# A change to a kernel

A Trainium2 kernel in raw Bass. Each change is traced through the code before it is run; then its result is given, and at the end why.

## The inputs

From the reference program:

~~~python
D_MODEL = 1024
BATCH = 1
SEQ = 1024
DEPTH = 1
ATTN_HEADS = 4
HEAD_DIM = 64
V_DIM = 2 * HEAD_DIM
ATTN_WIDTH = ATTN_HEADS * V_DIM
QK_WIDTH = ATTN_HEADS * 2 * HEAD_DIM
POOL_WINDOWS = (2, 4, 8, 16)
POOL_GROUPS = len(POOL_WINDOWS)
POOL_GROUP_DIM = 128
POOL_WIDTH = POOL_GROUPS * POOL_GROUP_DIM
N_BRANCHES = 2
GATE_WIDTH = N_BRANCHES * D_MODEL
IN_COLS = 2 * QK_WIDTH + ATTN_WIDTH + POOL_WIDTH + GATE_WIDTH
D_FF = 4 * D_MODEL
BLOCK_Q = 128
EPS = 1e-6
NEG_BIG = -1e30
kernel_name = "hybrid_diffattn_pool_gated_block"
_drawn_inputs = setup_inputs
def setup_inputs(seed: int = 0) -> dict:
    key = jax.random.key(seed)
    ks = jax.random.split(key, 20)
    f = jnp.float32
    nrm = lambda k, shape, s: jax.random.normal(k, shape, f) * s
    return {
        "x": jax.random.normal(ks[0], (BATCH, SEQ, D_MODEL), f),
        "norm1_g": 1.0 + nrm(ks[1], (DEPTH, D_MODEL), 0.1),
        "w_in": nrm(ks[2], (DEPTH, D_MODEL, IN_COLS), D_MODEL ** -0.5),
        "b_gate": nrm(ks[3], (DEPTH, GATE_WIDTH), 0.1),
        "q_norm_g": 1.0 + nrm(ks[4], (DEPTH, HEAD_DIM), 0.1),
        "k_norm_g": 1.0 + nrm(ks[5], (DEPTH, HEAD_DIM), 0.1),
        "lam_params": nrm(ks[6], (DEPTH, 4, HEAD_DIM), 0.1),
        "subln_g": 1.0 + nrm(ks[7], (DEPTH, V_DIM), 0.1),
        "pool_w": nrm(ks[8], (DEPTH, POOL_GROUPS, POOL_GROUP_DIM, POOL_GROUP_DIM), POOL_GROUP_DIM ** -0.5),
        "pool_scale": 1.0 + nrm(ks[9], (DEPTH, POOL_WIDTH), 0.1),
        "w_up_attn": nrm(ks[10], (DEPTH, ATTN_WIDTH, D_MODEL), ATTN_WIDTH ** -0.5),
        "w_up_pool": nrm(ks[11], (DEPTH, POOL_WIDTH, D_MODEL), POOL_WIDTH ** -0.5),
        "w_o": nrm(ks[12], (DEPTH, D_MODEL, D_MODEL), D_MODEL ** -0.5),
        "norm2_g": 1.0 + nrm(ks[13], (DEPTH, D_MODEL), 0.1),
        "w_mlp_in": nrm(ks[14], (DEPTH, D_MODEL, D_FF), D_MODEL ** -0.5),
        "w_mlp_out": nrm(ks[15], (DEPTH, D_FF, D_MODEL), D_FF ** -0.5),
    }
def setup_inputs(seed=0):
    import zlib
    import numpy as np
    out = dict(_drawn_inputs(seed))
    spreads = {}
    factors = {}
    for name, (base, spread) in spreads.items():
        noise = np.random.default_rng([zlib.crc32(name.encode()), seed]).standard_normal(out[name].shape)
        drawn = base * np.exp(spread * noise) if base else spread * noise
        out[name] = __import__('jax').numpy.asarray(drawn.astype(out[name].dtype))
    for name, factor in factors.items():
        out[name] = (out[name] * factor).astype(out[name].dtype)
    return out
~~~

## The kernel

This version passes the check below. Parts that the changes do not touch are left out, as marked.

~~~python
from contextlib import ExitStack
import concourse.bass as bass
from concourse import mybir
F32 = mybir.dt.float32
F32R = mybir.dt.float32r
ALU = mybir.AluOpType
ACT = mybir.ActivationFunctionType
AX = mybir.AxisListType
P = 128
KB = 1024
def trunk_layer(nc, x, norm1_g, w_in, b_gate, q_norm_g, k_norm_g, lam_params, subln_g,
                pool_w, pool_scale, w_up_attn, w_up_pool, w_o, norm2_g, w_mlp_in, w_mlp_out, y):
    _, SEQ, D = x.shape
    HEAD = q_norm_g.shape[1]
    VDIM = subln_g.shape[1]
    HEADS = w_up_attn.shape[1] // VDIM
    GROUPS = pool_w.shape[1]
# ... lines 18 to 22 left out
    T = SEQ // P
    KD = D // P
# ... lines 25 to 27 left out
    QK_COLS = HEADS * 2 * HEAD
    K0, V0 = QK_COLS, 2 * QK_COLS
    X0 = V0 + HEADS * VDIM
    G0 = X0 + GROUPS * P
    HALVES = (slice(0, HT), slice(HT, SEQ))
    ALL = slice(None)
    x_rows = x.rearrange("b (t p) d -> (b t) p d", p=P)
    y_rows = y.rearrange("b (t p) d -> (b t) p d", p=P)
    w_in_v = w_in.rearrange("l (k p) c -> (l p) k c", p=P)
# ... lines 37 to 42 left out
    with ExitStack() as ctx:
        BASE = 1152
        arena_used = []
        def at(name, kb, shape, dt=F32):
            off = BASE + int(kb * KB)
            size = 4
            for n in shape[1:]:
                size *= n
            arena_used.append(off + size)
            return nc.alloc_sbuf_tensor_at(name, shape, dt, offset=off)
        def both(name, kb, shape, apart):
            return (at(name + "_hi", kb, shape, F32R), at(name + "_lo", kb + apart, shape, F32R))
        featT = both("featT", 0, [P, KD, SEQ], 32)
        attnT = both("attnT", 64, [P, HEADS, SEQ], 16)
        h_row = [at(f"h_row{i}", 68 + 4 * i, [P, D]) for i in range(2)]
        g1_row = at("g1_row", 76, [P, D])
# ... lines 59 to 71 stand in the diff
        o_sum = [at(f"o_sum{i}", 212.5 + 0.5 * i, [P, P]) for i in range(2)]
        o_square = at("o_square", 213.5, [P, P])
        attn_norm = [at(f"attn_norm{i}", 214 + 0.5 * i, [P, P]) for i in range(2)]
        mixT = both("mixT", 96, [P, GROUPS, SEQ], 16)
# ... lines 76 to 81 left out
        LOW, HIGH = slice(0, HT), slice(HT, SEQ)
        GP = 2 * D // (2 * P)
        QG4 = KD // 2
        TOP, BOTTOM = slice(0, QG4), slice(QG4, KD)
# ... lines 86 to 134 left out
        o_raw = [[at(f"o_raw{i}_{j}", kb, [P, 4, HT]) for j, kb in enumerate(places)] for i, places in enumerate(O_PLACES)]
        o_lo = [[at(f"o_lo{i}_{j}", kb, [P, 4, HT], F32R) for j, kb in enumerate(places)] for i, places in enumerate(O_PLACES)]
        o11_lo = at("o11_lo", 184, [P, 4, HT], F32R)
        o22_lo = at("o22_lo", 208, [P, 4, HT], F32R)
        p7_acc = at("p7_acc", 208, [P, QN, HT])
# ... lines 140 to 145 stand in the diff
        BLOCK = 1024
        raw = [at(f"raw{i}", 192 + 4 * i, [P, BLOCK]) for i in range(4)]
        slot_hi = at("slot_hi", 160, [P, 4, BLOCK], F32R)
        slot_lo = at("slot_lo", 176, [P, 4, BLOCK], F32R)
        more_hi = at("more_hi", 64, [P, 4, BLOCK], F32R)
        more_lo = at("more_lo", 80, [P, 4, BLOCK], F32R)
        slots = [(slot_hi[:, i], slot_lo[:, i]) for i in range(4)]
        slots += [(more_hi[:, i], more_lo[:, i]) for i in range(4)]
        ident = at("ident", 216, [P, P])
        mask = at("mask", 217, [P, P])
        N_ROWS = 2 * D // P + GROUPS + 3
        vec_rows = at("vec_rows", 218, [N_ROWS, P])
# ... lines 158 to 164 left out
        neg_half, lam_sum, lam_exp, neg_lam, k_scale, sub_scale = sm(0, 4), sm(4, 2), sm(6, 2), sm(8), sm(9), sm(10)
# ... lines 166 to 178 left out
        bank = ctx.enter_context(nc.psum_tensor("bank", [P, 8, 512], F32))
        PROJ, TA, TB, OUT = 4, 5, 6, 7
        sems = {}
        def sem(name):
            sems[name] = ctx.enter_context(nc.semaphore(name))
            return sems[name]
        passed = sem("passed")
        raw_in = [sem(f"raw_in{i}") for i in range(4)]
        x_in = [sem(f"x_in{i}") for i in range(4)]
        res_in = [sem(f"res_in{i}") for i in range(3)]
        res_out = [sem(f"res_out{i}") for i in range(3)]
        pair_in = [sem(f"pair_in{i}") for i in range(2)]
        u_out = [sem(f"u_out{i}") for i in range(7)]
        acc_in = [sem(f"acc_in{i}") for i in range(2)]
# ... lines 193 to 202 stand in the diff
         ta_full, ta_hi, ta_free, tb_full, tb_hi, tb_free, score_full, max_ready, exp_ready, recip_ready,
         coef_ready, w_tok_ready, out_full, out_part, out_free, a_squared, a_mean, a_inv, a_scaled,
         a_normed) = (sem(n) for n in (
             "proj_full", "proj_free", "qk_squared", "qk_summed", "qk_mean", "qk_inv", "qk_normed", "v_hi",
             "v_ready", "ta_full", "ta_hi", "ta_free", "tb_full", "tb_hi", "tb_free", "score_full",
             "max_ready", "exp_ready", "recip_ready", "coef_ready", "w_tok_ready", "out_full", "out_part",
             "out_free", "a_squared", "a_mean", "a_inv", "a_scaled", "a_normed"))
        masked = sem("masked")
# ... lines 211 to 230 left out
        def wait(eng, s, value):
            if not isinstance(value, int) or value > 0:
                eng.wait_ge(s, value)
        def apart(eng):
            eng.sem_inc(passed, 1)
        def steps(h):
            return 4 if isinstance(h, int) and h == HEADS else T
        def lagged(h, s, lag):
            there = s < steps(h) and not (isinstance(h, int) and (s < lag if h == 0 else h == HEADS and s >= lag))
            return there, (s - lag) % T, T * h + s - lag, (h if s >= lag else h - 1)
# ... lines 241 to 253 stand in the diff
            return wide_window[g][g % 2] if g in POOL_GROUPS else window[g]
        def first_bank(p, i):
            return PROJ if p == 0 else 2 * ((p - 1) % 2) + i
# ... lines 257 to 283 left out
        def tile_left(r):
# ... lines 285 to 292 left out
                return (a_merged, 2 * (6 + d) + i + 1) if i < 2 else (mix_split, 4 + 2 * d + i - 1)
# ... lines 294 to 300 stand in the diff
            else:
                eng.wait_ge(late_in[p - 6], 16)
        def gate_raw_loaded(eng, p):
            eng.wait_ge(raw_in[0], 16 * (RAW_LOADS[0] + p + 1))
        def up_loaded(eng, u):
            eng.wait_ge(raw_in[u % 2], 16 * (RAW_LOADS[u % 2] + (GP, 1)[u % 2] + u // 2 + 1))
# ... lines 307 to 314 left out
        def k4(ap, n):
            return ap.rearrange("p (k c) -> p k c", k=n)
# ... lines 317 to 353 left out
            return (o11_lo, o22_lo if c == 0 else b[3], o_t3_lo, o_t2_lo, o_t4_lo, b[1], b[2])[i]
# ... lines 355 to 378 stand in the diff
            sp.dma_start(vec_rows[SG:SG + 1, :], subln_g).then_inc(vec_in, 16)
            for r, g in ((QG, q_norm_g), (KG, k_norm_g)):
                for c in range(2):
# ... lines 382 to 398 stand in the diff
                else:
                    sp.wait_ge(first_done, 4 if p == 6 else 8)
                sp.dma_start(late_raw[p - 4][:], gate_cols(2 * p, P)).then_inc(raw_in[2 * p - 7] if p < 6 else late_in[p - 6], 16)
# ... lines 402 to 615 left out
        @block.gpsimd
# ... lines 617 to 629 stand in the diff
                pool.tensor_scalar(ms, ss, 1.0 / n_mean, EPS, ALU.mult, ALU.add).then_inc(mean_sem, 1)
                pool.wait_ge(mean_sem, mean_n)
                pool.tensor_tensor(out, ms, neg_half[:, 0:n], ALU.pow).then_inc(inv_sem, 1)
            def x_inverse(t, squared, mean, inv):
                inverse_root(x_ss[:, t:t + 1], D, x_ms[:, t:t + 1], x_rstd[:, t:t + 1], 1, squared, t + 1, mean, t + 1, inv)
            def output_scale(t, u):
                wait(pool, a_normed, u - 1)
# ... lines 637 to 654 stand in the diff
                    now, into = (xpT[:, g, :] if i == 0 else wide_window[g][(i - 1) % 2]), wide_window[g][i % 2]
                    if i == 0:
                        pool.wait_ge(gate_done, MIXER0 - 1)
                        pool.wait_ge(proj_free, BANK_USES * HEADS)
                    else:
                        pool.wait_ge(wide_step, wide_steps[g] + 2 * i)
                    pool.tensor_copy(into[:, 0:sh], now[:, 0:sh]).then_inc(wide_step, 1)
# ... lines 662 to 684 stand in the diff
                head(h)
            head(HEADS)
# ... lines 687 to 702 left out
        def _(act):
            def split_hi(number, r, loads, slot, used=None, used_n=0, width=BLOCK):
                act.wait_ge(raw_in[r], 16 * loads)
                if used is not None:
                    wait(act, used, used_n)
                nc.scalar.activation(slot[0][:, 0:width], raw[r][:, 0:width], ACT.Copy).then_inc(w_hi, 1)
            def x_square(t):
                act.wait_ge(x_in[t % 4], 16 * (t // 4 + 1))
                wait(act, x_squared, t)
                nc.scalar.activation(square1[:], x_tile[t % 4][:], ACT.Square,
                                     accum_out=x_ss[:, t:t + 1]).then_inc(x_squared, 1)
            def x_hi(t):
                for b in range(2):
                    act.wait_ge(xT_full, 2 * t + b + 1)
                    nc.scalar.activation(featT[0][:, 4 * b:4 * b + 4, t * P:(t + 1) * P],
                                         k4(bank[:, x_bank(t, b), :], 4), ACT.Copy).then_inc(xT_hi, 1)
            def take_projection(h, s):
                there, t, u, _ = lagged(h, s, 0)
# ... lines 721 to 728 stand in the diff
                    act.wait_ge(proj_free, use_of(h, t))
                    wait(act, qk_summed, u)
# ... lines 731 to 740 stand in the diff
                                     accum_out=exp_sum[t % 2][:, c:c + 1]).then_inc(exp_ready, 1)
            def take_pool(use, g, i):
                act.wait_ge(proj_full, use)
                apart(act)
                nc.scalar.activation(xpT[:, bass.ds(g, 1), i * HT:(i + 1) * HT], bank[:, PROJ:PROJ + 1, :],
                                     ACT.Copy).then_inc(proj_free, 1)
            def take_attn(t, of, n):
                act.wait_ge(ta_full, n)
                apart(act)
                nc.scalar.activation(attnT[0][:, bass.ds(of, 1), t * P:(t + 1) * P], bank[:, TA:TA + 1, 0:P],
                                     ACT.Copy, scale=sub_scale).then_inc(ta_hi, 1)
            def head(h, middle=None, late=None, between=None):
                first = isinstance(h, int) and h == 0
# ... lines 754 to 764 stand in the diff
                        wait(act, a_mean, u)
                        wait(act, a_squared, u)
                        nc.scalar.activation(o_square[:], o_sum[t % 2][:], ACT.Square, scale=recip[t % 4][:, 0:1],
                                             accum_out=a_ss).then_inc(a_squared, 1)
                    soft, ts, us, _ = lagged(h, s, 2)
                    there, t, u, _ = lagged(h, s, 3)
# ... lines 771 to 809 left out
                    there, t, u, _ = lagged(h, s, 3)
                    if there:
                        act.wait_ge(out_full, u + 1)
                        wait(act, out_free, u)
                        nc.scalar.activation(o_part[:], bank[:, OUT, P:2 * P], ACT.Copy).then_inc(out_part, 1)
                    there, t, u, of = lagged(h, s, 4)
                    if there and not (last and t == T - 1):
                        take_attn(t, of, ta + 1)
                        ta = ta + 1
# ... lines 819 to 845 stand in the diff
            def keep_first(p):
                act.wait_ge(first_done, 2 * p + 1)
                if p == 3:
                    act.wait_ge(a_normed, T * HEADS)
                    act.wait_ge(out_free, T * HEADS)
                    act.wait_ge(a_squared, T * HEADS)
# ... lines 852 to 918 left out
            def late(s):
                if s == 2:
# ... lines 921 to 928 stand in the diff
# ... lines 929 to 1095 left out
        def _(dve):
            def split_lo(number, r, slot, width=BLOCK):
                dve.wait_ge(w_hi, number)
                nc.vector.tensor_tensor(slot[1][:, 0:width], raw[r][:, 0:width], slot[0][:, 0:width],
                                        ALU.subtract).then_inc(w_ready, 1)
            def x_norm(t):
                dve.wait_ge(x_inv, t + 1)
                if t == 0:
                    dve.wait_ge(g1_in, 16)
                wait(dve, xT_full, 2 * (t - 1))
                nc.vector.scalar_tensor_tensor(h_row[t % 2][:], x_tile[t % 4][:], x_rstd[:, t:t + 1], g1_row[:],
                                               ALU.mult, ALU.mult).then_inc(h_ready, 1)
            def x_lo(t):
                for b in range(2):
                    dve.wait_ge(xT_hi, 2 * t + b + 1)
                    dst = (slice(None), slice(4 * b, 4 * b + 4), slice(t * P, (t + 1) * P))
# ... lines 1112 to 1118 stand in the diff
                nc.vector.tensor_tensor(lam_prod[:], pairs[:, :, 0, :], pairs[:, :, 1, :], ALU.mult).then_inc(lam_step, 1)
                dve.wait_ge(lam_step, 1)
                nc.vector.tensor_reduce(lam_sum, lam_prod[:], AX.X, ALU.add).then_inc(lam_step, 1)
                dve.wait_ge(lam_exped, 1)
                nc.vector.tensor_tensor(lam_diff, lam_exp[:, 1:2], lam_exp[:, 0:1], ALU.subtract).then_inc(lam_step, 1)
                dve.wait_ge(lam_step, 3)
                nc.vector.tensor_scalar(neg_lam, lam_diff, -LAMBDA_INIT, None, ALU.add).then_inc(lam_step, 1)
                dve.wait_ge(lam_step, 4)
                dve.wait_ge(vec_full, 1)
                nc.vector.tensor_copy(col[:], bank[:, OUT, 0:N_ROWS]).then_inc(col_ready, 1)
                dve.wait_ge(col_ready, 1)
                nc.vector.scalar_tensor_tensor(k_scale, col[:, QG:QG + 1], float(HEAD) ** -0.5, col[:, KG:KG + 1],
                                               ALU.mult, ALU.mult).then_inc(col_ready, 1)
                nc.vector.tensor_scalar(sub_scale, col[:, SG:SG + 1], 1.0 - LAMBDA_INIT, None,
                                        ALU.mult).then_inc(col_ready, 1)
                dve.wait_ge(col_ready, 3)
            def normalise_qk(h, s):
                there, t, u, _ = lagged(h, s, 1)
# ... lines 1137 to 1142 left out
            def sum_squares(h, s):
                there, t, u, _ = lagged(h, s, 0)
# ... lines 1145 to 1147 left out
            def take_attn(t, of, n):
                dve.wait_ge(ta_hi, n)
                nc.vector.scalar_tensor_tensor(attnT[1][:, bass.ds(of, 1), t * P:(t + 1) * P],
                                               bank[:, TA:TA + 1, 0:P], sub_scale,
                                               attnT[0][:, bass.ds(of, 1), t * P:(t + 1) * P],
                                               ALU.mult, ALU.subtract).then_inc(ta_free, 1)
            def head(h, middle=None, between=None):
                first = isinstance(h, int) and h == 0
# ... lines 1156 to 1166 stand in the diff
                        normalise_qk(h, s)
# ... lines 1168 to 1177 left out
                    there, t, u, _ = lagged(h, s, 3)
# ... lines 1179 to 1186 left out
                    there, t, u, _ = lagged(h, s, 3)
                    if there and t >= 4:
                        dve.wait_ge(ta_hi, ta + 1)
# ... lines 1190 to 1197 stand in the diff
                        nc.vector.tensor_scalar(attn_norm[t % 2][:], o_sum[t % 2][:], a_scale[t % 2], None,
                                                ALU.mult).then_inc(a_normed, 1)
                    there, t, u, _ = lagged(h, s, 2)
# ... lines 1201 to 1212 left out
                    there, t, u, _ = lagged(h, s, 1)
# ... lines 1214 to 1222 left out
                    there, t, u, _ = lagged(h, s, 3)
                    if there:
                        dve.wait_ge(out_part, u + 1)
                        nc.vector.tensor_tensor(o_sum[t % 2][:], bank[:, OUT, 0:P], o_part[:], ALU.add).then_inc(out_free, 1)
                    there, t, u, of = lagged(h, s, 4)
                    if there and not (last and t == T - 1):
                        take_attn(t, of, ta + 1)
# ... lines 1230 to 1253 stand in the diff
            step = [0]
# ... lines 1255 to 1259 left out
            def sums(g):
                if g == 0:
                    dve.wait_ge(gate_done, MIXER0)
                src = xpT[:, g, :]
                for i in range(g + 1):
                    sh = 1 << i
                    dst = window[g] if i == g else window[2]
# ... lines 1267 to 1269 left out
                    src = dst
            def means(g):
                w = 2 << g
                src = window_of(g)
# ... lines 1274 to 1420 left out
            def merged_lo(k, half, nth):
                dve.wait_ge(m_hi, nth)
                nc.vector.tensor_tensor(featT[1][:, k, half], mergedT[:, k, half], featT[0][:, k, half],
                                        ALU.subtract).then_inc(m_split, 1)
            def middle(s):
                if s == 2:
# ... lines 1427 to 1432 stand in the diff
                if s == 2:
                    side_add(3)
            head(HEADS, middle, between)
# ... lines 1436 to 1776 left out
        def _(pe):
            def passes(out, pairs, start=True, stop=True):
                steps = [(a, b) for (ah, al), (bh, bl) in pairs for a, b in ((ah, bh), (al, bh), (ah, bl))]
                for i, (a, b) in enumerate(steps):
                    mm = nc.tensor.matmul(out, a, b, start=start and i == 0, stop=stop and i == len(steps) - 1)
                return mm
            def cut(pair, *idx):
                return (pair[0][idx], pair[1][idx])
            def wblock(i, n=8):
                return (k4(slots[i][0], n), k4(slots[i][1], n))
            def x_transpose(t):
# ... lines 1788 to 1817 stand in the diff
                    mm = passes(bank[:, PROJ, :], [(cut(w, ALL, k), cut(featT, ALL, k, HALVES[i]))],
                                start=k == 0, stop=k == KD - 1)
                if KD - 1 in ks:
                    mm.then_inc(proj_full, 1)
            def weights_transpose(t, c):
                n = min(t + 1, 4) if c == 0 else t - 3
                b = TB if c == 0 else TA
                for k in range(n):
                    mm = nc.tensor.transpose(bank[:, b, k * P:(k + 1) * P],
                                             w_tok[:, (4 * c + k) * P:(4 * c + k + 1) * P], ident[:])
                return mm
            def first_products(p, ks):
                w = wblock(p) if p < 4 else (late_hi[p - 4], late_lo[p - 4])
                for i in range(2):
# ... lines 1832 to 1848 left out
                    mm = passes(bank[:, first_bank(p, i), :], [(cut(w, ALL, k), cut(featT, ALL, k, LOW)) for k in mine],
                                start=begins, stop=ends)
                    if ends:
                        mm.then_inc(first_done, 1)
            def scores(h, s, tb):
                there, t, u, _ = lagged(h, s, 2)
                if not there:
# ... lines 1856 to 1863 stand in the diff
                    p1 = min(n, p0 + 512)
                    for i in range(3):
                        for c in range(2):
                            rows = slice(c * HEAD, (c + 1) * HEAD)
                            a = (qT[0], qT[1], qT[0])[i][rows, t * P:(t + 1) * P]
                            b = (kT[0], kT[0], kT[1])[i][rows, p0:p1]
                            mm = nc.tensor.matmul(bank[:, 2 * c + p0 // 512, 0:p1 - p0], a, b, start=i == 0,
                                                  stop=i == 2)
                            if i == 2 and p1 == n:
                                mm.then_inc(score_full, 1)
            def head(h):
                first = isinstance(h, int) and h == 0
# ... lines 1876 to 1882 stand in the diff
                            pool_project(h - 1, 1, ks)
# ... lines 1884 to 1888 left out
                    scores_first = projects and s in (1, POOL_STEP + 1)
# ... lines 1890 to 1897 stand in the diff
                    if there:
                        pe.wait_ge(w_tok_ready, u + 1)
                        wait(pe, tb_free, tb)
# ... lines 1901 to 1904 left out
                    if there and t >= 4:
                        wait(pe, ta_free, ta)
# ... lines 1907 to 1909 left out
# ... lines 1910 to 1921 stand in the diff
                        wait(pe, tb_free, tb)
                        nc.tensor.transpose(bank[:, TB, 0:P], qk_norm[t % 2][:, 0:P], ident[:])
# ... lines 1924 to 1932 stand in the diff
# ... lines 1933 to 1936 left out
                            wide = (bank[:, OUT, 0:2 * P], hi, v_tok[:, k, :, :].rearrange("p a b -> p (a b)"))
                            narrow = (bank[:, OUT, 0:P], lo, v_tok[:, k, 0, :])
                            for i, m in enumerate((wide, narrow) if k == 0 else (narrow, wide)):
                                mm = nc.tensor.matmul(*m, start=k == 0 and i == 0, stop=k == t and i == 1)
                        mm.then_inc(out_full, 1)
                    there, t, u, _ = lagged(h, s, 4)
                    if there:
                        pe.wait_ge(a_normed, u + 1)
                        wait(pe, ta_free, ta)
                        nc.tensor.transpose(bank[:, TA, 0:P], attn_norm[t % 2][:], ident[:]).then_inc(ta_full, 1)
                        ta = ta + 1
                    if s == POOL_STEP and projects:
# ... lines 1949 to 1956 stand in the diff
            SIDES = (cut(featT, ALL, TOP, HIGH), cut(featT, ALL, BOTTOM, HIGH), side2, side3, side4)
# ... lines 1958 to 2126 left out
~~~

## The check

Each version is built for the chip and then run in the instruction-level simulator with its race detector on. The run must end, and the outputs must be finite and agree with the reference within bounds. A version can fail by a data race, a semaphore race, a deadlock, NaN or inf, wrong values, a read of memory that it has not written, or a refusal by the build. The simulator fills memory that was never written with NaN and refuses most reads of bytes that still belong to an earlier tile.

## Change 1, to the kernel above

~~~diff
--- before.py
+++ after.py
@@ -59,13 +59,15 @@
         square1 = at("square1", 84, [P, D])
         qT = both("qT", 96, [P, SEQ], 4)
         kT = both("kT", 104, [P, SEQ], 4)
+        v_w = both("v_w", 96, [P, KD, HEADS * P], 16)
+        v_part = [at(f"v_part{i}", 144 + 4 * i, [P, HEADS, 2, P], F32R) for i in range(2)]
         v_tok = at("v_tok", 112, [P, T, 2, P], F32R)
         wT = [both(f"wT{c}", 120 + 4 * c, [P, 4, P], 2) for c in range(2)]
         xpT = at("xpT", 128, [P, GROUPS, SEQ])
         x_tile = [at(f"x_tile{i}", 128 + 4 * i, [P, D]) for i in range(4)]
         prob = [at(f"prob{c}", 144 + 4 * c, [P, SEQ]) for c in range(2)]
         w_tok = at("w_tok", 152, [P, SEQ])
-        qkv = [at(f"qkv{i}", kb, [P, 3 * P]) for i, kb in enumerate((156, 157.5, 221))]
+        qkv = [at(f"qkv{i}", kb, [P, 2 * P]) for i, kb in enumerate((156, 157.5, 221))]
         qk_norm = [at(f"qk_norm{i}", 208 + i, [P, 2 * P]) for i in range(2)]
         qk_square = at("qk_square", 210, [P, 4, HEAD])
         o_part = at("o_part", 212, [P, P])
@@ -140,6 +142,7 @@
         o_t3, o_t2, o_t4 = (at(f"o_t{n}", kb, [P, 4, HT]) for n, kb in ((3, 72), (2, 80), (4, 88)))
         o_t3_lo, o_t2_lo, o_t4_lo = (at(f"o_t{n}_lo", kb, [P, 4, HT], F32R) for n, kb in ((3, 72), (2, 80), (4, 88)))
         u_store = nc.dram_tensor("u_store", [7, PAIRS, P, HT], F32, kind="Internal").ap()
+        v_store = nc.dram_tensor("v_store", [HEADS, P, T, 2, P], F32R, kind="Internal").ap()
         first_store = nc.dram_tensor("first_store", [GP, P, HT], F32, kind="Internal").ap()
         gate_store = nc.dram_tensor("gate_store", [2 * GP, P, SEQ], F32, kind="Internal").ap()
         res_store = nc.dram_tensor("res_store", [T, P, D], F32, kind="Internal").ap()
@@ -193,10 +196,10 @@
         s_in = [sem(f"s_in{i}") for i in range(3)]
         o_in = [[sem(f"o_in{i}_{j}") for j in range(4)] for i in range(2)]
         vec_in, lam_sem, g1_in, g2_in, y_out = sem("vec_in"), sem("lam_sem"), sem("g1_in"), sem("g2_in"), sem("y_out")
-        zeroed, const_ready, ident_ready, mask_ready = (sem(n) for n in (
-            "zeroed", "const_ready", "ident_ready", "mask_ready"))
+        zeroed, const_ready = sem("zeroed"), sem("const_ready")
         vec_full, col_ready, lam_step, lam_exped = (sem(n) for n in ("vec_full", "col_ready", "lam_step", "lam_exped"))
         w_hi, w_ready = sem("w_hi"), sem("w_ready")
+        v_full, v_out, v_in = sem("v_full"), sem("v_out"), sem("v_in")
         x_squared, x_mean, x_inv, h_ready, xT_full, xT_hi, xT_split = (sem(n) for n in (
             "x_squared", "x_mean", "x_inv", "h_ready", "xT_full", "xT_hi", "xT_split"))
         (proj_full, proj_free, qk_squared, qk_summed, qk_mean, qk_inv, qk_normed, v_hi, v_ready,
@@ -241,13 +244,15 @@
         def at_head(h, per_head, missing):
             return 0 if isinstance(h, int) and h == 0 else per_head * h - missing
         def x_bank(t, b):
-            return 2 * b + (t != 1)
+            return 2 * (t % 2) + b
+        def v_bank(t):
+            return PROJ + t % 2
+        def head_w(h, i):
+            return HEADS + 3 * h + 1 + i
         POOL_STEP = 5
         BANK_USES = T + 2
         def use_of(h, t):
             return BANK_USES * h + t + 1 + (t > POOL_STEP)
-        X_TILES = ((1, 2), (3,), (4,), (5,), (6,), (7,))
-        PIECES = (1, 1, 2)
         FIRST_W = 4 * HEADS + 1
         GROUP_ORDER = (0, 1, 3, 2)
         def window_of(g):
@@ -294,7 +299,7 @@
             return p_gated, r - 23
         POOL_ORDER = (1, 0)
         WO_PLACE = (2, 3, 2, 3, 2, 3, 0, 1)
-        RAW_LOADS = (HEADS + 1, HEADS + 1, PIECES[2] * (HEADS + 1), HEADS + 1)
+        RAW_LOADS = (HEADS + 2, HEADS + 2, 2, HEADS + 2)
         def late_loaded(eng, p):
             if p < 6:
                 eng.wait_ge(raw_in[2 * p - 7], 16 * (RAW_LOADS[2 * p - 7] + 1))
@@ -355,24 +360,40 @@
         block = ctx.enter_context(nc.Block())
         @block.sync
         def _(sp):
-            def load(r, src, number, parts=8, behind=4, pieces=1):
-                wait(sp, w_ready, number - behind)
-                if not isinstance(number, int):
+            def load_x(t):
+                wait(sp, h_ready, t - 3)
+                sp.dma_start(x_tile[t % 4][:], x_rows[t]).then_inc(x_in[t % 4], 16)
+            def load_v_w(i):
+                src = w_in_v[:, 2 * i:2 * i + 2, V0:V0 + HEADS * P]
+                sp.dma_start(k4(raw[i][:], 2), src).then_inc(raw_in[i], 16)
+            def load(r, src, left):
+                sp.wait_ge(w_ready, left)
+                if not isinstance(left, int):
                     apart(sp)
-                dst, n = k4(raw[r][:], parts), parts // pieces
-                for i in range(pieces):
-                    sp.dma_start(dst[:, n * i:n * i + n], src[:, n * i:n * i + n]).then_inc(raw_in[r], 16)
+                sp.dma_start(k4(raw[r][:], KD), src).then_inc(raw_in[r], 16)
             def load_head(h):
-                for i, c0 in enumerate((0, K0, V0)):
-                    load(i, w_in_v[:, :, bass.ds(c0 + h * P, P)], 4 * h + 1 + i, pieces=PIECES[i])
-                load(3, w_in_v[:, :, bass.ds(X0 + (GROUPS - 1 - h) * P, P)], 4 * h + 4)
-            sp.dma_start(x_tile[0][:], x_rows[0]).then_inc(x_in[0], 16)
-            for i, c0 in enumerate((0, K0, V0)):
-                load(i, w_in_v[:, :, c0:c0 + P], 1 + i, pieces=PIECES[i])
-                if i == 0:
-                    sp.dma_start(g1_row[:], norm1_g.to_broadcast([P, D])).then_inc(g1_in, 16)
-            sp.dma_start(x_tile[1][:], x_rows[1]).then_inc(x_in[1], 16)
-            sp.dma_start(x_tile[2][:], x_rows[2]).then_inc(x_in[2], 16)
+                first = isinstance(h, int)
+                for i, c0 in enumerate((0, K0)):
+                    load(i, w_in_v[:, :, bass.ds(c0 + h * P, P)], 1 + i if first else head_w(h, i) - 3)
+                load(3, w_in_v[:, :, bass.ds(X0 + (GROUPS - 1 - h) * P, P)], 4 if first else head_w(h, 2) - 3)
+            def load_v(h):
+                if isinstance(h, int):
+                    sp.wait_ge(v_full, T)
+                    sp.wait_ge(v_out, 16 * T)
+                    src = v_store[h:h + 1]
+                else:
+                    sp.wait_ge(out_full, T * h)
+                    apart(sp)
+                    src = v_store[bass.ds(h, 1)]
+                sp.dma_start(v_tok[:], src.rearrange("o p t a c -> (o p) t a c")).then_inc(v_in, 16)
+            load_x(0)
+            load_v_w(0)
+            sp.dma_start(g1_row[:], norm1_g.to_broadcast([P, D])).then_inc(g1_in, 16)
+            load_v_w(1)
+            load_x(1)
+            load_v_w(2)
+            load_v_w(3)
+            load_x(2)
             rows_of = lambda v: v.rearrange("l (j p) -> (l j) p", p=P)
             sp.dma_start(vec_rows[BG:PS, :], rows_of(b_gate)).then_inc(vec_in, 16)
             sp.dma_start(vec_rows[PS:SG, :], rows_of(pool_scale)).then_inc(vec_in, 16)
@@ -382,17 +403,25 @@
                     sp.dma_start(vec_rows[r:r + 1, c * HEAD:(c + 1) * HEAD], g).then_inc(vec_in, 16)
             sp.dma_start(lam_in[:].rearrange("p a b -> p (a b)"),
                          lam_params.rearrange("l a b -> l (a b)").to_broadcast([P, 4 * HEAD])).then_inc(lam_sem, 16)
-            sp.dma_start(x_tile[3][:], x_rows[3]).then_inc(x_in[3], 16)
-            for t in range(4, T):
-                sp.wait_ge(h_ready, t - 3)
-                sp.dma_start(x_tile[t % 4][:], x_rows[t]).then_inc(x_in[t % 4], 16)
-            load(3, w_in_v[:, :, X0 + (GROUPS - 1) * P:X0 + GROUPS * P], 4)
+            def store_v(t):
+                sp.wait_ge(v_ready, t + 1)
+                sp.dma_start(v_store[:, :, t].rearrange("h p a c -> p h a c"), v_part[t % 2][:]).then_inc(v_out, 16)
+            load_x(3)
+            load_x(4)
+            load_x(5)
+            load_head(0)
+            for t in range(T):
+                if t + 6 < T:
+                    load_x(t + 6)
+                store_v(t)
+            load_v(0)
             with sp.Fori(1, HEADS) as h:
                 load_head(h)
+                load_v(h)
             def gate_cols(n, width):
                 return w_in_v[:, :, G0 + n * P:G0 + n * P + width]
             for p in range(4):
-                load(p, gate_cols(2 * p, P), FIRST_W + p, pieces=(*PIECES, 1)[p])
+                load(p, gate_cols(2 * p, P), (head_w(HEADS - 1, 0), head_w(HEADS - 1, 1), 3, head_w(HEADS - 1, 2))[p])
             def load_late(p):
                 if p < 6:
                     sp.wait_ge(w_ready, FIRST_W + (1 if p == 4 else 3))
@@ -617,13 +646,12 @@
         def _(pool):
             pool.memset(ident[:], 0.0).then_inc(zeroed, 1)
             pool.memset(mask[:], 0.0).then_inc(zeroed, 1)
-            pool.memset(neg_half, -0.5).then_inc(const_ready, 1)
-            pool.wait_ge(zeroed, 2)
+            pool.memset(neg_half, -0.5).then_inc(zeroed, 1)
+            pool.wait_ge(zeroed, 3)
             pool.affine_select(out=ident[:], in_=ident[:], compare_op=ALU.not_equal, fill=1.0, base=0,
-                               pattern=[[-1, P]], channel_multiplier=1).then_inc(ident_ready, 1)
+                               pattern=[[-1, P]], channel_multiplier=1).then_inc(const_ready, 1)
             pool.affine_select(out=mask[:], in_=mask[:], compare_op=ALU.is_ge, fill=NEG_BIG, base=0,
-                               pattern=[[-1, P]], channel_multiplier=1).then_inc(mask_ready, 1)
-            pool.wait_ge(const_ready, 1)
+                               pattern=[[-1, P]], channel_multiplier=1).then_inc(const_ready, 1)
             def inverse_root(ss, n_mean, ms, out, n, src, src_n, mean_sem, mean_n, inv_sem):
                 pool.wait_ge(src, src_n)
                 apart(pool)
@@ -637,18 +665,6 @@
                 inverse_root(a_ss, VDIM, a_ms, a_rstd, 1, a_squared, u + 1, a_mean, u + 1, a_inv)
                 pool.wait_ge(a_inv, u + 1)
                 pool.tensor_tensor(a_scale[t % 2], a_rstd, recip[t % 4][:, 0:1], ALU.mult).then_inc(a_scaled, 1)
-            def split_v(h, s):
-                there, t, u, of = lagged(h, s, 2)
-                if not there:
-                    return
-                if t == 0:
-                    wait(pool, out_full, T * of)
-                pool.wait_ge(proj_free, use_of(of, t))
-                apart(pool)
-                v = qkv[t % 3][:, 2 * P:3 * P]
-                pool.tensor_copy(v_tok[:, t, 0, :], v).then_inc(v_hi, 1)
-                pool.wait_ge(v_hi, u + 1)
-                pool.tensor_tensor(v_tok[:, t, 1, :], v, v_tok[:, t, 0, :], ALU.subtract).then_inc(v_ready, 1)
             def wide_sums(g, rounds):
                 for i in rounds:
                     sh = 1 << i
@@ -662,23 +678,15 @@
                     pool.tensor_tensor(into[:, sh:], now[:, sh:], now[:, 0:SEQ - sh], ALU.add).then_inc(wide_step, 1)
             def head(h):
                 for s in range(steps(h)):
-                    if isinstance(h, int) and h == 0 and s < len(X_TILES):
-                        for t in X_TILES[s]:
-                            if t + 2 < T:
-                                x_inverse(t + 2, x_squared, x_mean, x_inv)
                     there, t, u, _ = lagged(h, s, 4)
                     if there:
                         output_scale(t, u)
-                    if s < 2:
-                        split_v(h, s)
                     there, t, u, _ = lagged(h, s, 0)
                     if there:
                         wait(pool, qk_normed, u - 1)
                         inverse_root(qk_ss[t % 2], HEAD, qk_ms, qk_rstd[t % 2], 4,
                                      qk_summed, u + 1, qk_mean, u + 1, qk_inv)
-                    if s >= 2:
-                        split_v(h, s)
-            for t in range(3):
+            for t in range(T):
                 x_inverse(t, x_squared, x_mean, x_inv)
             head(0)
             with pool.Fori(1, HEADS) as h:
@@ -721,8 +729,7 @@
                 if there:
                     act.wait_ge(proj_full, use_of(h, t))
                     wait(act, qk_normed, u - 1 if t < 2 else u - 2)
-                    wait(act, v_ready, u - 1 if t < 2 else u - 2)
-                    nc.scalar.activation(qkv[t % 3][:], bank[:, PROJ, 0:3 * P], ACT.Copy).then_inc(proj_free, 1)
+                    nc.scalar.activation(qkv[t % 3][:], bank[:, PROJ, 0:2 * P], ACT.Copy).then_inc(proj_free, 1)
             def square_qk(h, s):
                 there, t, u, _ = lagged(h, s, 0)
                 if there:
@@ -731,10 +738,12 @@
                     nc.scalar.activation(qk_square[:].rearrange("p a b -> p (a b)"), qkv[t % 3][:, 0:2 * P],
                                          ACT.Square).then_inc(qk_squared, 1)
             def head_weights(h, i):
-                split_hi(4 * h + 5 + i, i, PIECES[i] * (h + 2), slots[i], proj_full, use_of(h, T - 1))
+                split_hi(head_w(h + 1, i), i, h + 3, slots[i], proj_full, use_of(h, T - 1))
             def exponential(c, t, u):
                 n = (t + 1) * P
                 act.wait_ge(max_ready, 2 * u + c + 1)
+                if isinstance(u, int) and u == 0:
+                    act.wait_ge(v_out, 16 * T)
                 wait(act, w_tok_ready, u)
                 nc.scalar.activation(prob[c][:, 0:n], bank[:, 2 * c:2 * c + 2, :].rearrange("p a b -> p (a b)")[:, 0:n],
                                      ACT.Exp, bias=neg_max[t % 2][:, c:c + 1],
@@ -754,11 +763,6 @@
                 last = steps(h) < T
                 ta, tb = at_head(h, 12, 7), at_head(h, 2 * T, 4)
                 for s in range(steps(h)):
-                    if first and s < len(X_TILES):
-                        for t in X_TILES[s]:
-                            if t + 2 < T:
-                                x_square(t + 2)
-                            x_hi(t)
                     there, t, u, _ = lagged(h, s, 4)
                     if there:
                         act.wait_ge(out_free, u + 1)
@@ -819,27 +823,44 @@
                     if s == 0 and not first:
                         take_projection(h, s)
                         square_qk(h, s)
-                    if first and s == 0:
-                        act.wait_ge(lam_step, 2)
-                        nc.scalar.activation(lam_exp, lam_sum, ACT.Exp).then_inc(lam_exped, 1)
                     if s == POOL_STEP and s < steps(h):
                         if first:
                             act.wait_ge(h_ready, T)
                         take_pool(BANK_USES * h + POOL_STEP + 2, GROUPS - 1 - h, 0)
                     if s == 2 and steps(h) == T:
-                        split_hi(4 * h + 4, 3, h + 1, slots[3], proj_full, BANK_USES * h)
+                        split_hi(head_w(h, 2), 3, h + 2, slots[3], proj_full, BANK_USES * h)
                     if s == T - 1:
-                        for i in range(3):
+                        for i in range(2):
                             head_weights(h, i)
                     if between:
                         between(s)
+            def v_w_hi(i):
+                act.wait_ge(raw_in[i], 16)
+                nc.scalar.activation(v_w[0][:, 2 * i:2 * i + 2, :], k4(raw[i][:], 2), ACT.Copy).then_inc(w_hi, 1)
+            def v_hi_part(t):
+                act.wait_ge(v_full, t + 1)
+                wait(act, v_out, 16 * (t - 1))
+                nc.scalar.activation(v_part[t % 2][:, :, 0, :], k4(bank[:, v_bank(t), :], HEADS), ACT.Copy).then_inc(v_hi, 1)
             x_square(0)
-            for i in range(3):
-                split_hi(1 + i, i, PIECES[i], slots[i])
-                if i == 1:
-                    x_hi(0)
+            v_w_hi(0)
+            v_w_hi(1)
+            x_hi(0)
+            v_w_hi(2)
+            v_w_hi(3)
             x_square(1)
             x_square(2)
+            for t in range(T):
+                if t + 1 < T:
+                    x_hi(t + 1)
+                if t + 3 < T:
+                    x_square(t + 3)
+                v_hi_part(t)
+                if t == 4:
+                    act.wait_ge(lam_step, 2)
+                    nc.scalar.activation(lam_exp, lam_sum, ACT.Exp).then_inc(lam_exped, 1)
+                if t == 5:
+                    split_hi(head_w(0, 0), 0, 2, slots[0])
+                    split_hi(head_w(0, 1), 1, 2, slots[1])
             head(0)
             with act.Fori(1, HEADS) as h:
                 head(h)
@@ -921,8 +942,10 @@
                     c11_sigmoid(0)
                     keep_first(1)
             def between(s):
+                if s == 0:
+                    split_hi(FIRST_W + 2, 2, 2, slots[2])
                 if s == 1:
-                    split_hi(FIRST_W + 3, 3, HEADS + 1, slots[3], proj_full, BANK_USES * HEADS)
+                    split_hi(FIRST_W + 3, 3, HEADS + 2, slots[3], proj_full, BANK_USES * HEADS)
             head(HEADS, middle, late, between)
             late_weights(4)
             keep_first(2)
@@ -1112,7 +1135,7 @@
                     nc.vector.tensor_tensor(featT[1][dst], k4(bank[:, x_bank(t, b), :], 4), featT[0][dst],
                                             ALU.subtract).then_inc(xT_split, 1)
             def head_weights(h, i):
-                split_lo(4 * h + 5 + i, i, slots[i])
+                split_lo(head_w(h + 1, i), i, slots[i])
             def vectors():
                 dve.wait_ge(lam_sem, 16)
                 pairs = lam_in[:].rearrange("p (a b) c -> p a b c", b=2)
@@ -1156,11 +1179,6 @@
                 last = steps(h) < T
                 ta, tb_parts = at_head(h, 12, 7), at_head(h, 3 * T, 5)
                 for s in range(steps(h)):
-                    if first and s < len(X_TILES):
-                        for t in X_TILES[s]:
-                            if t + 1 < T:
-                                x_norm(t + 1)
-                            x_lo(t)
                     there, t, u, _ = lagged(h, s, 2)
                     late_scores = there and t >= 3
                     if late_scores:
@@ -1190,8 +1208,6 @@
                         nc.vector.tensor_tensor(wT[1][1][:, 0:t - 3, :], k4(bank[:, TA, 0:(t - 3) * P], t - 3),
                                                 wT[1][0][:, 0:t - 3, :], ALU.subtract).then_inc(ta_free, 1)
                         ta = ta + 1
-                    if s == 0 and not first:
-                        head_weights(h - 1, 2)
                     there, t, u, _ = lagged(h, s, 4)
                     if there:
                         dve.wait_ge(a_scaled, u + 1)
@@ -1230,24 +1246,43 @@
                         ta = ta + 1
                     if s == 0 and not first:
                         sum_squares(h, s)
-                    if first and s == 0:
-                        vectors()
                     if s == 2 and steps(h) == T:
-                        split_lo(4 * h + 4, 3, slots[3])
+                        split_lo(head_w(h, 2), 3, slots[3])
                     if s == T - 1:
                         head_weights(h, 0)
                         head_weights(h, 1)
                     if between:
                         between(s)
-            dve.wait_ge(mask_ready, 1)
+            dve.wait_ge(const_ready, 2)
             for i in range(16):
                 nc.vector.memset(count_inv[:, i:i + 1], 1.0 / (i + 1))
+            def v_w_lo(i):
+                dve.wait_ge(w_hi, i + 1)
+                cut = (slice(None), slice(2 * i, 2 * i + 2))
+                nc.vector.tensor_tensor(v_w[1][cut], k4(raw[i][:], 2), v_w[0][cut], ALU.subtract).then_inc(w_ready, 1)
+            def v_lo_part(t):
+                dve.wait_ge(v_hi, t + 1)
+                part = v_part[t % 2]
+                nc.vector.tensor_tensor(part[:, :, 1, :], k4(bank[:, v_bank(t), :], HEADS), part[:, :, 0, :],
+                                        ALU.subtract).then_inc(v_ready, 1)
             x_norm(0)
-            for i in range(3):
-                split_lo(1 + i, i, slots[i])
-                if i == 1:
-                    x_lo(0)
+            v_w_lo(0)
+            v_w_lo(1)
+            x_lo(0)
             x_norm(1)
+            v_w_lo(2)
+            v_w_lo(3)
+            for t in range(T):
+                if t + 1 < T:
+                    x_lo(t + 1)
+                if t + 2 < T:
+                    x_norm(t + 2)
+                v_lo_part(t)
+                if t == 4:
+                    vectors()
+                if t == 5:
+                    split_lo(head_w(0, 0), 0, slots[0])
+                    split_lo(head_w(0, 1), 1, slots[1])
             head(0)
             with dve.Fori(1, HEADS) as h:
                 head(h)
@@ -1427,6 +1462,8 @@
                     c11_add(0)
                     side_add(2)
             def between(s):
+                if s == 0:
+                    split_lo(FIRST_W + 2, 2, slots[2])
                 if s == 1:
                     split_lo(FIRST_W + 3, 3, slots[3])
                     side_add(1)
@@ -1788,30 +1825,30 @@
                 pe.wait_ge(h_ready, t + 1)
                 for b in range(2):
                     if t > 1:
-                        pe.wait_ge(xT_split, 2 * (t - 1 if t > 2 else 0) + b + 1)
+                        pe.wait_ge(xT_split, 2 * (t - 2) + b + 1)
                     for k in range(4):
                         kk = 4 * b + k
                         mm = nc.tensor.transpose(bank[:, x_bank(t, b), k * P:(k + 1) * P],
                                                  h_row[t % 2][:, kk * P:(kk + 1) * P], ident[:])
                     mm.then_inc(xT_full, 1)
             def project(h, t, ks):
-                first = isinstance(h, int)
                 if 0 in ks:
                     if t == 0:
-                        pe.wait_ge(w_ready, 4 * h + 3)
-                    if first:
-                        pe.wait_ge(xT_split, 2 * t + 2)
-                    wait(pe, proj_free, use_of(h, t) - 1)
-                out = bank[:, PROJ, 0:3 * P].rearrange("p (m c) -> p m c", m=3)
+                        pe.wait_ge(w_ready, head_w(h, 1))
+                    if isinstance(h, int) and t == 0:
+                        pe.wait_ge(v_ready, T - 1)
+                    else:
+                        wait(pe, proj_free, use_of(h, t) - 1)
+                out = k4(bank[:, PROJ, 0:2 * P], 2)
                 for k in ks:
                     a = cut(featT, ALL, k, slice(t * P, (t + 1) * P))
-                    b = (slot_hi[:, 0:3, k * P:(k + 1) * P], slot_lo[:, 0:3, k * P:(k + 1) * P])
+                    b = (slot_hi[:, 0:2, k * P:(k + 1) * P], slot_lo[:, 0:2, k * P:(k + 1) * P])
                     mm = passes(out, [(a, b)], start=k == 0, stop=k == KD - 1)
                 if KD - 1 in ks:
                     mm.then_inc(proj_full, 1)
             def pool_project(h, i, ks):
                 if 0 in ks:
-                    pe.wait_ge(w_ready, 4 * h + 4)
+                    pe.wait_ge(w_ready, head_w(h, 2))
                     pe.wait_ge(proj_free, BANK_USES * h + (POOL_STEP + 1 if i == 0 else BANK_USES - 1))
                 w = wblock(3)
                 for k in ks:
@@ -1856,8 +1893,6 @@
                     return
                 n = (t + 1) * P
                 pe.wait_ge(tb_free, tb)
-                if isinstance(h, int) and h == 0 and t == 4:
-                    pe.wait_ge(xT_split, 2 * T)
                 for c in range(2):
                     wait(pe, exp_ready, 2 * (u - 1) + c + 1)
                 for p0 in range(0, n, 512):
@@ -1876,7 +1911,6 @@
                 last = steps(h) < T
                 ta, tb = at_head(h, 12, 7), at_head(h, 2 * T, 4)
                 for s in range(steps(h)):
-                    x_tiles = X_TILES[s] if first and s < len(X_TILES) else ()
                     projects = lagged(h, s, 0)[0]
                     def part(ks):
                         if s == 0 and not first:
@@ -1890,8 +1924,6 @@
                     if scores_first:
                         scores(h, s, tb)
                     part(range(second))
-                    for t in x_tiles if s else x_tiles[:1]:
-                        x_transpose(t)
                     if not scores_first:
                         scores(h, s, tb)
                     there, t, u, _ = lagged(h, s, 3)
@@ -1910,12 +1942,6 @@
                     part(range(third, 8))
                     if last and s == steps(h) - 1:
                         first_products(3, range(KD))
-                    if first and s == 0:
-                        for t in x_tiles[1:]:
-                            x_transpose(t)
-                        pe.wait_ge(vec_in, 16 * 7)
-                        nc.tensor.transpose(bank[:, OUT, 0:N_ROWS], vec_rows[:],
-                                            ident[0:N_ROWS, 0:N_ROWS]).then_inc(vec_full, 1)
                     there, t, u, _ = lagged(h, s, 1)
                     if there:
                         pe.wait_ge(qk_normed, u + 1)
@@ -1924,9 +1950,10 @@
                         nc.tensor.transpose(bank[:, TB, P:2 * P], qk_norm[t % 2][:, P:2 * P],
                                             ident[:]).then_inc(tb_full, 1)
                         tb = tb + 1
-                    there, t, u, _ = lagged(h, s, 3)
+                    there, t, u, of = lagged(h, s, 3)
                     if there:
-                        pe.wait_ge(v_ready, u + 1)
+                        if t == 0:
+                            pe.wait_ge(v_in, 16 * of + 16)
                         wait(pe, out_free, u)
                         for k in range(t + 1):
                             if k == 0:
@@ -1949,8 +1976,25 @@
                         pool_project(h, 0, range(8))
                     if s == 0 and not first and projects:
                         project(h, 0, range(8))
-            pe.wait_ge(ident_ready, 1)
+            pe.wait_ge(const_ready, 1)
+            def v_project(t):
+                pe.wait_ge(xT_split, 2 * t + 2)
+                wait(pe, v_ready, t - 1)
+                for k in range(KD):
+                    if t == 0 and k % 2 == 0:
+                        pe.wait_ge(w_ready, k // 2 + 1)
+                    mm = passes(bank[:, v_bank(t), :], [(cut(featT, ALL, k, slice(t * P, (t + 1) * P)), cut(v_w, ALL, k))],
+                                start=k == 0, stop=k == KD - 1)
+                mm.then_inc(v_full, 1)
             x_transpose(0)
+            for t in range(T):
+                if t + 1 < T:
+                    x_transpose(t + 1)
+                v_project(t)
+                if t == 2:
+                    pe.wait_ge(vec_in, 16 * 7)
+                    nc.tensor.transpose(bank[:, OUT, 0:N_ROWS], vec_rows[:],
+                                        ident[0:N_ROWS, 0:N_ROWS]).then_inc(vec_full, 1)
             head(0)
             with pe.Fori(1, HEADS) as h:
                 head(h)
~~~

### Trace

**1. The hunks in order.**
- Memory: `v_w` hi is at 96..112 KB and lo at 112..128. `v_part[0..1]` are at 144 and 148, 4 KB each. `qkv` shrinks to 2P columns.
- DRAM: `v_store` is added.
- Semaphores: `v_full, v_out, v_in` are added. `ident_ready` and `mask_ready` fold into `const_ready`.
- Numbering: `x_bank`, `v_bank` (banks 4 and 5), `head_w` and `RAW_LOADS` are new or changed.
- SP: `load_x`, `load_v_w`, `load`, `load_head`, `load_v` and `store_v` are new or rewritten, and the gate loads get new thresholds.
- Pool: `neg_half` goes to `zeroed`, `split_v` is removed, and all eight `x_inverse` calls come first.
- ACT: Q/K is copied without V. `v_w_hi`, `v_hi_part`, a `v_out` wait in `exponential` and slot 2 in `between(0)` are added.
- DVE: `v_w_lo` and `v_lo_part` are added, and `vectors` moves.
- PE: `v_project` is added, `project` is narrower, the V wait becomes `v_in`, and the x transposes move to the front.

**2. Memory overlaps.** Does `v_w` collide with `qT`, `kT` (96..112), `v_tok` (112..120) or `wT` (120..128)? `load_v(0)` has `sp.wait_ge(v_full, T)`, so all eight V products are finished. The first `qT` write follows `proj_full`, which PE raises after `v_project(7)`, and matmuls complete in program order. `wT` comes later still. `v_part` lies on `prob[0]` and `prob[1]`; the first exponential waits `v_out` 128, which is all eight stores. These overlaps are ordered.

**3. Weight counters.** `v_w` makes `w_ready` 1..4. `head_w(0,0)=5` and `head_w(0,1)=6`, then pool weights 7 at s=2, then 8 and 9 at s=7. Middle: `head_w(2,·)` is 11, 12, 13. Last head: pool 16, then `head_w(4,0)=17=FIRST_W` and 18, then `between` gives 19 and 20. ACT and DVE emit them in the same order. Every number agrees.

**4. Raw buffers.** `raw_in[0]` counts one V load, four head loads and one gate load, so 6 = HEADS+2. `head_weights(h,i)` waits `h + 3` loads: 3 for head 1 and 6 for the gate. `raw_in[2]` has 2 loads, and `raw_in[3]` waits `h + 2`. Reuse: `head_w(h, i) - 3` is the preceding head's split of the same buffer. Gate thresholds are 14, 15, 3 and 16, each the last consumer of its raw. Consistent.

**5. Start-up deadlock?** SP reaches `load_x(3)` (no wait), then `load_x(4)` at h_ready 1 and `load_x(5)` at h_ready 2. DVE gives h_ready 2 by `x_norm(1)`, before `v_w_lo(2)`. `load_head(0)` needs `w_ready` 1, 2, 4, all in DVE's prologue. `load_x(6)` needs h_ready 3, from `x_norm(2)` in DVE trip 0. `x_square(6)` is in ACT trip 3, and `load_x(7)` needs h_ready 4 from DVE trip 1. In trip 4 ACT waits `lam_step` 2, which `vectors()` gives before its own wait on `lam_exped`. PE's `vec_full` comes after trip 2. No cycle appears.

**6. PSUM.** `x_transpose(2)` waits `xT_split` 1 and 2, the release of banks 0 and 1 by tile 0. `x_transpose(7)` waits 11 and 12, tile 5 leaving banks 2 and 3. `v_project(t)` waits `v_ready` t-1, so tile t-2 has left bank 4 or 5. `project(0,0)` waits 7, which covers tile 6 in bank 4. Bank 5's first later use follows a DVE product issued after `v_lo_part(7)`. ACT and DVE reads of one bank are chained by `v_hi`. Closed.

**7. V load per head.** `load_v(1)` waits `out_full` 8, reached at s=2 of head 1; PE then waits `v_in` 32 at s=3. For head 3 it is 24 and 64. Only one such load is in flight, because its predecessor was consumed. `load_head(1)` needs `w_ready` 7, 8's predecessors 5 and 6 being done, and precedes `load_v(1)`, so head 0's s=7 split is served. No circular wait.

**8. Operands.** V products write 512 fp32 columns, one full bank. `v_w_hi` views 1024 elements as [P,2,512], matching the DMA. `v_part`, `v_store` and `v_tok` are all F32R, so the HWDGE copies do not cast. `neg_half` is ordered by `zeroed` 3. `const_ready` 1 is the first Pool select and 2 the second; the Skill page on TensorE gives each Q7 a strict FIFO, and the GPSIMD page has completion require all eight cores. Legal.

**9. Reuse of `v_part`.** The store is `.then_inc(v_out, 16)`, and every store uses the one `v_out`. ACT waits `wait(act, v_out, 16 * (t - 1))` before writing `v_part[t % 2]`. Can a different store meet that threshold?
- t=0 and 1: values -16 and 0, no wait is emitted.
- t=2: the threshold is 16, meant for store 0. SP's store 1 is gated only by `sp.wait_ge(v_ready, 2)`, raised by `v_lo_part(1)`. ACT's other gate, `v_full` 3, needs only `v_ready` 1. So stores 0 and 1 can both be in flight at this wait.
- t=5: the threshold is 64, with store 4 able to run beside store 3.
- t=7: the threshold is 96, with store 6 able to run beside store 5.

Does anything on SP hold store 1 until store 0 lands? Between them is only `load_x(7)`, which waits `h_ready` 4. `store_v` has no `v_out` wait. None of the printed lines does.

**10. Does queue order save it?** The Trainium skill's page "DMA: Bandwidth & Descriptors" says a semaphore receives +1 from each of up to 16 engines, completion is not FIFO per issuing engine, and two in-flight DMAs sharing one semaphore can satisfy an earlier threshold with the later one's increments. Here 15 increments of store 0 and 1 of store 1 make 16 while one engine is still reading `v_part[0]`. ACT may then overwrite the hi half, and DVE the lo half. The wait does not identify store 0. `x_in` has four semaphores and `raw_in` one per buffer, so those paths are not ambiguous; `vec_in` is awaited only at its total.

**11. Other `v_out` waits.** `load_v(0)` and `exponential` wait 128, the total of all stores, so they are unambiguous. The scope of the fault is ACT's waits for t=2..7.

**12. Slot 2.** Its split moves to `between(0)`, still number 19. The lines that fix `first_products(2)`'s wait are left out. The printed Q/K projection reads only `0:2` of the slots, so the new write does not meet that reader.

**13. Weighing.** Layout, counts, banks and start-up close. What stays open is `v_out`: the intermediate thresholds 16..96 can be met by increments from two unordered stores. It occurs in the V prologue, before any head's work. The overwritten `v_part` bytes are its consequence, so the semaphore race ranks ahead of the data race. Some doubt remains over whether timing or the detector's treatment of one SP queue hides it. The forecast is a semaphore race on `v_out`.

Verdict before the run: it fails with a semaphore race (chance of passing: 26 in 100).

### Result

The version was refused by the build.

~~~text
ValueError: only gpsimd can initiate dmas that cast (dtypes that differ, or float32r to float32r), but attempted to cast in_=AP(tensor=SBTensorHandle(name='v_part0_63', shape=VecI64([128, 4, 2, 128]), dtype=dt.float32r, base_partition=0, manual_sbuf_range=(148608, 152704), manual_base_name='v_part0', donated_from=None), offset=0, ap=[[1024, 128], [256, 4], [128, 2], [1, 128]], const_val=None, runtime_checks=(), dep_tracking_offset=None) to out=AP(tensor=DRamTensorHandle(name='v_store', shape=VecI64([4, 128, 8, 2, 128]), dtype=dt.float32r, base_partition=0, manual_sbuf_range=None, manual_base_name=None, donated_from=None), offset=0, ap=[[2048, 128], [262144, 4], [128, 2], [1, 128]], const_val=None, runtime_checks=(), dep_tracking_offset=None)
  line 2168, in kernel: trunk_layer(nc, *args)
  line 361, in trunk_layer: @block.sync
  line 416, in _: store_v(t)
  line 408, in store_v: sp.dma_start(v_store[:, :, t].rearrange("h p a c -> p h a c"), v_part[t % 2][:]).then_inc(v_out, 16)
~~~

## Trying a fix

The build refuses `store_v(t)`: an SP DMA copies `v_part0`, float32r, into `v_store`, float32r, and a float32r destination counts as a cast, which only gpsimd may issue. The `F32R` in the added `v_store` line sets it off; `load_v` repeats the slip into `v_tok`. A repair on SP needs float32 destinations on both DMAs, yet float32r operands written by an engine for PE. Hence `v_store` becomes `F32`, `load_v` fills an `F32` tensor at 112 KB, and Pool rewrites it in place as `v_tok`. Step 9's fault would surface next: `v_out` 16 can mix stores 0 and 1. Odd stores therefore count on `v_in`, ahead of the loads, and Pool counts on `v_hi` after its eight prologue increments, so no further semaphore is needed.

~~~diff
--- before.py
+++ after.py
@@ -63,4 +63,5 @@
         v_part = [at(f"v_part{i}", 144 + 4 * i, [P, HEADS, 2, P], F32R) for i in range(2)]
         v_tok = at("v_tok", 112, [P, T, 2, P], F32R)
+        v_raw = at("v_raw", 112, [P, T, 2, P])
         wT = [both(f"wT{c}", 120 + 4 * c, [P, 4, P], 2) for c in range(2)]
         xpT = at("xpT", 128, [P, GROUPS, SEQ])
@@ -143,5 +144,5 @@
         o_t3_lo, o_t2_lo, o_t4_lo = (at(f"o_t{n}_lo", kb, [P, 4, HT], F32R) for n, kb in ((3, 72), (2, 80), (4, 88)))
         u_store = nc.dram_tensor("u_store", [7, PAIRS, P, HT], F32, kind="Internal").ap()
-        v_store = nc.dram_tensor("v_store", [HEADS, P, T, 2, P], F32R, kind="Internal").ap()
+        v_store = nc.dram_tensor("v_store", [HEADS, P, T, 2, P], F32, kind="Internal").ap()
         first_store = nc.dram_tensor("first_store", [GP, P, HT], F32, kind="Internal").ap()
         gate_store = nc.dram_tensor("gate_store", [2 * GP, P, SEQ], F32, kind="Internal").ap()
@@ -200,5 +201,6 @@
         vec_full, col_ready, lam_step, lam_exped = (sem(n) for n in ("vec_full", "col_ready", "lam_step", "lam_exped"))
         w_hi, w_ready = sem("w_hi"), sem("w_ready")
-        v_full, v_out, v_in = sem("v_full"), sem("v_out"), sem("v_in")
+        v_full, v_in = sem("v_full"), sem("v_in")
+        v_out = (sem("v_out"), v_in)
         x_squared, x_mean, x_inv, h_ready, xT_full, xT_hi, xT_split = (sem(n) for n in (
             "x_squared", "x_mean", "x_inv", "h_ready", "xT_full", "xT_hi", "xT_split"))
@@ -380,5 +382,6 @@
                 if isinstance(h, int):
                     sp.wait_ge(v_full, T)
-                    sp.wait_ge(v_out, 16 * T)
+                    for i in range(2):
+                        sp.wait_ge(v_out[i], 8 * T)
                     src = v_store[h:h + 1]
                 else:
@@ -386,5 +389,5 @@
                     apart(sp)
                     src = v_store[bass.ds(h, 1)]
-                sp.dma_start(v_tok[:], src.rearrange("o p t a c -> (o p) t a c")).then_inc(v_in, 16)
+                sp.dma_start(v_raw[:], src.rearrange("o p t a c -> (o p) t a c")).then_inc(v_in, 16)
             load_x(0)
             load_v_w(0)
@@ -406,5 +409,5 @@
             def store_v(t):
                 sp.wait_ge(v_ready, t + 1)
-                sp.dma_start(v_store[:, :, t].rearrange("h p a c -> p h a c"), v_part[t % 2][:]).then_inc(v_out, 16)
+                sp.dma_start(v_store[:, :, t].rearrange("h p a c -> p h a c"), v_part[t % 2][:]).then_inc(v_out[t % 2], 16)
             load_x(3)
             load_x(4)
@@ -687,4 +690,8 @@
                         inverse_root(qk_ss[t % 2], HEAD, qk_ms, qk_rstd[t % 2], 4,
                                      qk_summed, u + 1, qk_mean, u + 1, qk_inv)
+                    if s == 2 and steps(h) == T:
+                        pool.wait_ge(v_in, 16 * h + 8 * T + 16)
+                        apart(pool)
+                        pool.tensor_copy(v_tok[:], v_raw[:]).then_inc(v_hi, 1)
             for t in range(T):
                 x_inverse(t, x_squared, x_mean, x_inv)
@@ -744,5 +751,6 @@
                 act.wait_ge(max_ready, 2 * u + c + 1)
                 if isinstance(u, int) and u == 0:
-                    act.wait_ge(v_out, 16 * T)
+                    for i in range(2):
+                        act.wait_ge(v_out[i], 8 * T)
                 wait(act, w_tok_ready, u)
                 nc.scalar.activation(prob[c][:, 0:n], bank[:, 2 * c:2 * c + 2, :].rearrange("p a b -> p (a b)")[:, 0:n],
@@ -840,5 +848,5 @@
             def v_hi_part(t):
                 act.wait_ge(v_full, t + 1)
-                wait(act, v_out, 16 * (t - 1))
+                wait(act, v_out[t % 2], 16 * (t // 2))
                 nc.scalar.activation(v_part[t % 2][:, :, 0, :], k4(bank[:, v_bank(t), :], HEADS), ACT.Copy).then_inc(v_hi, 1)
             x_square(0)
@@ -1954,5 +1962,5 @@
                     if there:
                         if t == 0:
-                            pe.wait_ge(v_in, 16 * of + 16)
+                            pe.wait_ge(v_hi, of + T + 1)
                         wait(pe, out_free, u)
                         for k in range(t + 1):
~~~

Neither V DMA has a float32r destination, and PE reads float32r that Pool wrote. The store semaphores reach 64 each; later increments of `v_in` follow SP's wait for 64, and Pool's of `v_hi` follow every DVE wait on it. Pool's s=2 wait needs `out_full` 8h from PE's s=2, so no cycle is seen. Risks are the store's float32r source still being refused, the in-place rewrite, and left-out lines about slot 2. Chance of passing: 66 in 100.

The patched version was refused by the build.

~~~text
ValueError: only gpsimd can initiate dmas that cast (dtypes that differ, or float32r to float32r), but attempted to cast in_=AP(tensor=SBTensorHandle(name='v_part0_63', shape=VecI64([128, 4, 2, 128]), dtype=dt.float32r, base_partition=0, manual_sbuf_range=(148608, 152704), manual_base_name='v_part0', donated_from=None), offset=0, ap=[[1024, 128], [256, 4], [128, 2], [1, 128]], const_val=None, runtime_checks=(), dep_tracking_offset=None) to out=AP(tensor=DRamTensorHandle(name='v_store', shape=VecI64([4, 128, 8, 2, 128]), dtype=dt.float32, base_partition=0, manual_sbuf_range=None, manual_base_name=None, donated_from=None), offset=0, ap=[[2048, 128], [262144, 4], [128, 2], [1, 128]], const_val=None, runtime_checks=(), dep_tracking_offset=None)
  line 2176, in kernel: trunk_layer(nc, *args)
  line 363, in trunk_layer: @block.sync
  line 419, in _: store_v(t)
[cut]
~~~

### A second try, on top of the first

The run shows that the first patch fell short: the message now names a float32 `v_store`, so that side is mended, yet `store_v(t)` is still refused because `v_part0` is float32r. The dtypes then differ, and a float32r source bars an SP copy as well. A repair on SP needs float32 at both ends, but a `v_part` declared float32 would hold an unrounded high half and a zero remainder. So ACT and DVE now put the same plain V into its two halves. Pool splits after the load: the copy rounds half 0 into `v_tok`, and the subtraction takes that from half 1, in place. Pool therefore raises `v_hi` twice a head, and PE waits for T + 2·of + 2. `load_v` already has float32 at both ends.

~~~diff
--- before.py
+++ after.py
@@ -61,5 +61,5 @@
         kT = both("kT", 104, [P, SEQ], 4)
         v_w = both("v_w", 96, [P, KD, HEADS * P], 16)
-        v_part = [at(f"v_part{i}", 144 + 4 * i, [P, HEADS, 2, P], F32R) for i in range(2)]
+        v_part = [at(f"v_part{i}", 144 + 4 * i, [P, HEADS, 2, P]) for i in range(2)]
         v_tok = at("v_tok", 112, [P, T, 2, P], F32R)
         v_raw = at("v_raw", 112, [P, T, 2, P])
@@ -693,5 +693,8 @@
                         pool.wait_ge(v_in, 16 * h + 8 * T + 16)
                         apart(pool)
-                        pool.tensor_copy(v_tok[:], v_raw[:]).then_inc(v_hi, 1)
+                        pool.tensor_copy(v_tok[:, :, 0, :], v_raw[:, :, 0, :]).then_inc(v_hi, 1)
+                        pool.wait_ge(v_hi, 2 * h + T + 1)
+                        pool.tensor_tensor(v_tok[:, :, 1, :], v_raw[:, :, 1, :], v_tok[:, :, 0, :],
+                                           ALU.subtract).then_inc(v_hi, 1)
             for t in range(T):
                 x_inverse(t, x_squared, x_mean, x_inv)
@@ -1272,6 +1275,5 @@
                 dve.wait_ge(v_hi, t + 1)
                 part = v_part[t % 2]
-                nc.vector.tensor_tensor(part[:, :, 1, :], k4(bank[:, v_bank(t), :], HEADS), part[:, :, 0, :],
-                                        ALU.subtract).then_inc(v_ready, 1)
+                nc.vector.tensor_copy(part[:, :, 1, :], k4(bank[:, v_bank(t), :], HEADS)).then_inc(v_ready, 1)
             x_norm(0)
             v_w_lo(0)
@@ -1962,5 +1964,5 @@
                     if there:
                         if t == 0:
-                            pe.wait_ge(v_hi, of + T + 1)
+                            pe.wait_ge(v_hi, 2 * of + T + 2)
                         wait(pe, out_free, u)
                         for k in range(t + 1):
~~~

Both V DMAs now join float32 to float32, so the cast refusal should end. Pool's two operations write every byte of `v_tok` as float32r, the second after the first has completed, and the count before head h is T + 2h. The split has the arithmetic of the removed one. What remains open is the in-place use of `v_raw` and `v_tok`, the counter shared by ACT and Pool, and the left-out waits around slot 2 and the head steps. Chance of passing: 66 in 100.

The patched version passed the check.

The run confirms that the build accepts both V copies with float32 at each end, and that counts and values hold; the patched version was not run on a chip. The patch cures the fault. It gives up part of the change: Pool again splits V in every head, and `v_store` carries V twice. No printed line or run shows the first try's need for "float32r operands written by an engine". The separate `v_out` counters were not tested alone.

## Why change 1 failed

The dtypes at the two ends of an SP copy decide the case. The Trainium skill's page "DMA: Bandwidth & Descriptors" makes every copy into float32r a cast, and casts belong to the GpSimd queue. The first try's run adds the source side: for the build, float32r into float32 is a pair of dtypes that differ, so an SP copy needs plain float32 at both ends. Before the change V made no trip through DRAM: Pool's `split_v` wrote `v_tok` from `qkv`, and no printed SP copy touched a float32r tensor.

On a chip. The build refuses this version, so no program exists and nothing reaches a chip.

The trace in hindsight. Step 8 went wrong. It says "`v_part`, `v_store` and `v_tok` are all F32R, so the HWDGE copies do not cast." It assumed that equal dtypes mean no cast. The DMA page cited in step 10 states the opposite for a float32r destination, and the declarations together with `sp.dma_start` were enough to apply it. A build refusal also comes before any race, so it outranks step 13's finding.

Steps 9 and 10 found a separate weakness: stores 0 and 1 can both be in flight while ACT waits for 16 on the shared `v_out`. No run tested it, because the build stopped first. The patched version does not have it: even stores count on `v_out` and odd stores on `v_in`, and the next store on either is issued only after ACT's wait for the one before.

Step 7 words one wait loosely. For `load_head(1)` the thresholds are 5, 6 and 7; its conclusion stands.

To carry over. When a change adds a DMA issued from any engine but gpsimd, compare the dtypes at its two ends. The build refuses it where they differ or where both are float32r, so float32 data that makes a round trip needs plain float32 at both ends of the store and of the load back, or a DMA issued from gpsimd.
